# A change to a kernel

A Trainium2 kernel in raw Bass. Each change is traced through the code before it is run; then its result is given, and at the end why.

## The inputs

From the reference program:

~~~python
D_MODEL = 1024
BATCH = 1
SEQ = 256
DEPTH = 1
N_MEM = 256
HEAD_DIM = 64
FOX_HEADS = D_MODEL // HEAD_DIM
FOX_W = FOX_HEADS * HEAD_DIM
SB_HEADS = D_MODEL // HEAD_DIM
SB_W = SB_HEADS * HEAD_DIM
LRU_W = D_MODEL
LRU_BLOCKS = D_MODEL // HEAD_DIM
LRU_BW = LRU_W // LRU_BLOCKS
LRU_CONV = 4
LRU_C = 8.0
MEM_HEADS = 4
MEM_HD = D_MODEL // MEM_HEADS
MEM_W = MEM_HEADS * MEM_HD
N_BRANCH = 4
BRANCH_W = D_MODEL
D_FF = ((8 * D_MODEL // 3 + 255) // 256) * 256
FFN_CONV = 3
Q_BLOCK = 128
EPS = 1e-6
N_IN = 3 * FOX_W + FOX_HEADS + 2 * LRU_W + 3 * SB_W + MEM_W + N_BRANCH * D_MODEL
DEPTH_2 = 2
GRID_W = 64
CTX_LEN = 256
BRANCH_W_2 = 512
NA_HEADS = 8
NA_DH = BRANCH_W_2 // NA_HEADS
NA_WIN_R = 8
NA_WIN_C = 16
DA_HEADS = 4
DA_DH = 64
DA_VD = 2 * DA_DH
DA_QK = DA_HEADS * 2 * DA_DH
GM_GROUPS = 4
GM_CHUNK = 128
GM_GW = BRANCH_W_2 // GM_GROUPS
N_BRANCH_2 = 3
N_EXPERTS = 16
EC_CAPACITY = 2
EXPERT_FF = 1024
ROPE_THETA = 10000.0
ROPE_AXIS = DA_DH // 2
N_MOD = 6
def setup_inputs(seed=0):
    out = dict(first_inputs(seed))
    for name, value in second_inputs(seed + 1).items():
        if name != "x":
            out[name + "_2"] = value
    return out
def setup_inputs(seed=0):
    import zlib
    import numpy as np
    out = dict(_drawn_inputs(seed))
    spreads = {}
    factors = {'attn_norm_g': 5.416,
     'mem_norm_g': 8.0,
     'fox_q_norm_g': 8.0,
     'fox_k_norm_g': 8.0,
     'lru_conv_b': 4.619,
     'lru_b_a': 21.411,
     'lru_b_x': 8.0,
     'mem_q_norm_g': 8.0,
     'mem_k_norm_g': 8.0,
     'b_gate': 8.0,
     'ffn_norm_g': 4.198,
     'ffn_conv_b': 8.0,
     'g_norm1_2': 3.32,
     'g_norm2_2': 4.277,
     'na_rpb_2': 25.742,
     'da_lam_q1_2': 7.172,
     'da_lam_k1_2': 8.0,
     'da_lam_q2_2': 5.335,
     'da_lam_k2_2': 43.196,
     'da_subln_g_2': 25.078,
     'gm_ln_g_2': 5.86,
     'gm_ln_b_2': 8.0,
     'gm_b_s_2': 3.535}
    for name, (base, spread) in spreads.items():
        noise = np.random.default_rng([zlib.crc32(name.encode()), seed]).standard_normal(out[name].shape)
        drawn = base * np.exp(spread * noise) if base else spread * noise
        out[name] = jnp.asarray(drawn.astype(out[name].dtype))
    for name, factor in factors.items():
        out[name] = (out[name] * factor).astype(out[name].dtype)
    return out
~~~

## The kernel

This version passes the check below. Parts that the changes do not touch are left out, as marked.

~~~python
import math
from contextlib import ExitStack
import numpy as np
import concourse.bass as bass
from concourse import mybir
F32 = mybir.dt.float32
F32R = mybir.dt.float32r
ACT = mybir.ActivationFunctionType
ALU = mybir.AluOpType
AX = mybir.AxisListType
P = 128
D = 1024
DC = D // P
T = 256
TT = T // P
HD = 64
# ... lines 17 to 19 left out
LAYERS = 2
# ... lines 21 to 27 left out
EPS = 1e-6
# ... lines 29 to 35 left out
NB = 8
# ... lines 37 to 88 left out
    at = 22 * 4
# ... lines 90 to 100 left out
    for layer in range(LAYERS):
# ... lines 102 to 110 left out
def _block_places(layer):
    oldest = EXPERTS_AT[layer] // 2 % R
    pairs = [f"ring{((oldest + 1) // 2 + j) % 3}" for j in range(3)]
    if layer == 0:
        once, turn = ["hi", "far", *pairs, "near"], ["hi", "far", *pairs]
    else:
        once, turn = [*pairs, "hi", "far", "near", "a1", "spare"], [*pairs, "hi", "far", "a1"]
# ... lines 118 to 129 left out
SPLIT_AT = [p for p in range(PIECES) if RAW[p] == SPLIT]
SPLIT_NO = np.concatenate([[0], np.cumsum(RAW == SPLIT)])
GPS_LOW = np.zeros(PIECES + 64, bool)
def _mark_low():
    split = np.array(SPLIT_AT)
    block = 226
    layer = MIX_PIECES
# ... lines 137 to 140 left out
class Cursor:
# ... lines 142 to 148 left out
        self.turn = 0
# ... lines 150 to 155 left out
    def base(self, kind):
        return self.rounds.get(kind, 0)
# ... lines 158 to 176 left out
        self.ring, self.turn = list(banks), 0
# ... lines 178 to 185 left out
    def bank(self, g=None):
        return self.place(self.g if g is None else g)[0]
    def bank_use(self, k=0, g=None):
        v = self.place(self.g if g is None else g)[1] + k
        return v if self.i is None else v + self.i * self.banks_per
# ... lines 191 to 196 left out
def build(nc, a, out):
    ctx = ExitStack()
    with ctx:
        sb = lambda name, shape: ctx.enter_context(nc.sbuf_tensor(name, shape, F32))
        sem = lambda name: ctx.enter_context(nc.semaphore(name))
# ... lines 202 to 213 left out
        XT = sb("XT", [P, DC, 2 * T])
        par = sb("par", [P, N_PAR])
        MOD = sb("MOD", [P, LAYERS * MODC, 2])
        ada_par = sb("ada_par", [P, LAYERS * MODC + 2 * DC])
# ... lines 218 to 220 left out
        nvar = sb("nvar", [P, 4])
        idle = sb("idle", [P, 2])
        hvar = sb("hvar", [P, 4, 16])
        ps = ctx.enter_context(nc.psum_tensor("ps", [P, 8, 512], F32))
# ... lines 225 to 230 left out
        def p2(name, c=0, n=1):
            lo = PAR2[name][0] + c
            return par[:, lo:lo + n]
        ident = cst("ident")
# ... lines 235 to 238 left out
        def wk(at, *shape):
            n = int(np.prod(shape))
            v = WK[:, at:at + n]
            if len(shape) == 1:
                return v
            names = "abcd"[:len(shape)]
            return v.rearrange(f"p ({' '.join(names)}) -> p {' '.join(names)}",
                               **{x: s for x, s in zip(names[1:], shape[1:])})
# ... lines 247 to 252 left out
        bank_full = [sem(f"bank_full{b}") for b in range(NB)]
        bank_free = [sem(f"bank_free{b}") for b in range(NB)]
        block_landed = {name: sem(f"block_landed_{name}") for name in BLOCK_NAMES}
        second_half_landed = sem("second_half_landed")
        block_used = sem("block_used")
        stage_done = sem("stage_done")
        loads = sem("loads")
# ... lines 260 to 265 stand in the diff
        att_scores = sem("att_scores")
        att_nmax = sem("att_nmax")
        att_read = sem("att_read")
        att_exp = sem("att_exp")
        att_probs = sem("att_probs")
        att_turned = sem("att_turned")
# ... lines 272 to 287 left out
        norm_sd = sem("norm_sd")
# ... lines 289 to 292 left out
        rstd_ready = sem("rstd_ready")
# ... lines 294 to 352 left out
        def barrier(eng, cur):
            if cur.who == "act":
                ahead_of.append(cur.s)
            if cur.who == "pool":
                lows(eng, cur)
            eng.drain().then_inc(stage_done, 1)
            cur.stage += 1
            eng.wait_ge(stage_done, 4 * cur.stage)
        def split_hi(act, cur):
# ... lines 362 to 367 left out
            nc.scalar.activation(piece_hi[:, no % 4, :], ring[:, slot, at:at + PIECE], ACT.Copy).then_inc(hi_done[no % 4], 1)
# ... lines 369 to 399 left out
        def next_piece(eng, cur, n=1):
# ... lines 401 to 452 left out
        def idle_bank(pe, cur, n):
            b, used = cur.next_bank()
            if used:
                pe.wait_ge(bank_free[b], used)
            idle_products(pe, n, ps[:, b, 0:2 * P])
        def bank_parts(pe, cur, parts, turn=False):
            b = cur.bank()
            if cur.taken_before():
                pe.wait_ge(bank_free[b], cur.bank_use())
            for rows, at, n, pairs in parts:
                for k, (l, r) in enumerate(pairs):
                    if turn:
                        last = nc.tensor.transpose(ps[0:rows, b, at:at + n], l, r)
                    else:
                        last = nc.tensor.matmul(ps[0:rows, b, at:at + n], l, r,
                                                start=(k == 0), stop=(k == len(pairs) - 1))
            last.then_inc(bank_full[b], 1)
            cur.g += 1
        def read_bank(eng, cur, mine, op, piece=False):
            b = cur.bank()
            if mine:
                eng.wait_ge(bank_full[b], cur.bank_use(1))
                if piece:
                    eng.sem_inc(piece_used[cur.p % 4], 1)
                op(ps[:, b, :]).then_inc(bank_free[b], 1)
            cur.g += 1
            if piece:
                next_piece(eng, cur)
        def skip_fm(eng, cur, banks, kc=DC):
            for j in range(banks):
                read_bank(eng, cur, False, None, piece=(kc == DC or j % 2 == 1))
        def fm_banks(pe, cur, moving, n, banks, kc=DC, ready=None):
            for c in range(banks):
                b = cur.bank()
                if cur.taken_before():
                    pe.wait_ge(bank_free[b], cur.bank_use())
# ... lines 489 to 498 left out
                last.then_inc(bank_full[b], 1)
# ... lines 500 to 502 left out
        def tm_piece(pe, cur, t0, tt, j):
            banks = [cur.bank(cur.g + m) for m in range(tt)]
            hi, lo = piece_of(pe, cur)
            for m in range(tt):
                if j == 0 and cur.bank_use(0, cur.g + m) > 0:
                    pe.wait_ge(bank_free[banks[m]], cur.bank_use(0, cur.g + m))
# ... lines 509 to 513 left out
                if j == 3:
                    last.then_inc(bank_full[banks[m]], 1)
# ... lines 516 to 522 left out
        def copies(eng, who, cur, dst, banks, n, scale=1.0, func=None, tm=False, first=0, passed=0):
# ... lines 524 to 535 left out
        def split_x_act(act, cur, groups):
            for src_, hi in groups:
                nc.scalar.activation(hi, src_, ACT.Copy).then_inc(x_hi, 1)
# ... lines 539 to 544 left out
        SQ = wk(0, DC, 2 * T)
        RB = wk(4096, 2048)
        HF = SQ
        FG = wk(4608, 4, T)
        def skip_banks(cur, n):
            cur.g += n
# ... lines 551 to 571 left out
        def att_pe(pe, cur, at, also=lambda slot: None, idle_n=(0, 0)):
# ... lines 573 to 589 left out
            def turn(r, j):
# ... lines 591 to 641 left out
        def att_act(act, cur, steps, at, also=lambda slot: None):
# ... lines 643 to 658 left out
            def copy(r, j):
# ... lines 660 to 668 left out
                nc.scalar.activation(dst, src, ACT.Copy).then_inc(att_copied, 1)
            def save(r):
                act.wait_ge(att_y, CREDIT + base + r + 1)
                dst, src = at["save"](r)
                nc.scalar.activation(dst, src, ACT.Copy).then_inc(att_saved, 1)
# ... lines 674 to 693 left out
        def att_dve(dve, cur, steps, at, also=lambda slot: None):
# ... lines 695 to 759 left out
        QT, KT, VT = wk(6400, DC, T), wk(6400 + 2048, DC, T), wk(6400 + 4096, TT, D)
# ... lines 761 to 773 left out
        def turn_in_read(eng, who, cur, tiles, col0, behind=None):
# ... lines 775 to 784 left out
        SQ_TURN, SQ_OUT, SQ_DOWN, SQ_MIX, SQ_BACK = (
            (wk(at, DC, 2 * T), added) for at, added in ((8192, 5), (8192, 7), (1024, 7), (16640, 7), (0, 5)))
        def table(steps, func):
            steps(nc.scalar.activation(idle[:, 1:2], idle[:, 0:1], func))
        def square_act(act, cur, sq, n, c, *written):
            for g in written:
                act.wait_ge(bank_free[cur.bank(g)], cur.bank_use(1, g))
            nc.scalar.activation(sq[0][:, c, 0:n], XT[:, c, 0:n], ACT.Square).then_inc(sq_done, 1)
# ... lines 793 to 801 left out
        def norm_sums_pe(pe, cur, sq, n):
            sq, added = sq
            b, base = cur.bank(), cur.base("norm")
            if cur.taken_before():
                pe.wait_ge(bank_free[b], cur.bank_use())
            order = [*range(added, DC - 2), 0, *range(max(added, DC - 2), DC)]
            for i, c in enumerate(order):
                if c == 0:
                    pe.wait_ge(sq_sum, base + 1)
                else:
                    pe.wait_ge(sq_done, base * DC + c + 1)
                for m in range(n // P):
                    last = nc.tensor.matmul(ps[:, b, 2 * m:2 * m + 2], sq[:, c, m * P:(m + 1) * P], ones[:, 0:2],
                                            start=(i == 0 and m == 0), stop=(i == len(order) - 1 and m == n // P - 1))
            last.then_inc(bank_full[b], 1)
            cur.g += 1
            cur.add("norm", 1)
        def norm_spread_pe(pe, cur, n):
            b = cur.bank()
            if cur.taken_before():
                pe.wait_ge(bank_free[b], cur.bank_use())
            idle_products(pe, 2 if n > T else 3, ps[:, b, 0:2 * P])
            pe.wait_ge(rstd_ready, cur.base("rstd") + 1)
            for m in range(n // P):
                last = nc.tensor.transpose(ps[:, b, m * P:(m + 1) * P], nvar[:, m:m + 1].to_broadcast([P, P]), ident)
            last.then_inc(bank_full[b], 1)
            cur.g += 1
            cur.add("rstd", 1)
        def norm_hi_act(act, cur, c, st, shift, split):
# ... lines 831 to 833 left out
            if split and shift:
                nc.scalar.activation(AH[:, c, tok], HF[:, c, tok], ACT.Identity, bias=shift(c, st)).then_inc(x_hi, 1)
            elif split:
                nc.scalar.activation(AH[:, c, tok], HF[:, c, tok], ACT.Copy).then_inc(x_hi, 1)
            elif shift:
                nc.scalar.activation(HF[:, c, tok], HF[:, c, tok], ACT.Identity, bias=shift(c, st)).then_inc(hf_done, 1)
            cur.add("normed", 1)
            cur.add("x", 1 if split else 0)
        def main_norm_act(act, cur, steps, n, shift=None, split=True, streams=None):
            g = cur.g
            act.wait_ge(bank_free[cur.bank(g)], cur.bank_use(1, g))
            nc.scalar.activation(nvar[:, 0:n // P], nvar[:, 0:n // P], ACT.Sqrt).then_inc(norm_sd, 1)
            skip_banks(cur, 1)
            b = cur.bank()
            act.wait_ge(bank_full[b], cur.bank_use(1))
            if n > T:
                nc.scalar.activation(RB[:, 0:T], ps[:, b, 0:T], ACT.Copy).then_inc(rb_half, 1)
            nc.scalar.activation(RB[:, n - T:n], ps[:, b, n - T:n], ACT.Copy).then_inc(bank_free[b], 1)
            skip_banks(cur, 1)
            for c in range(DC):
                for st in range(streams or n // T):
                    norm_hi_act(act, cur, c, st, shift, split)
        def norm_product_dve(dve, cur, c, st, gain):
            tok = slice(st * T, (st + 1) * T)
            nc.vector.scalar_tensor_tensor(HF[:, c, tok], XT[:, c, tok], gain(c, st), RB[:, tok], ALU.mult, ALU.mult)                .then_inc(normed, 1)
        def norm_low_dve(dve, cur, c, st, shift):
# ... lines 860 to 864 left out
            else:
                nc.vector.tensor_tensor(AL[:, c, tok], HF[:, c, tok], f32(AH[:, c, tok]), ALU.subtract).then_inc(x_lo, 1)
            cur.add("x", 1)
        def main_norm_dve(dve, cur, steps, n, gain, shift=None, split=True, streams=None, between=lambda: None):
            tiles = n // P
            read_bank(dve, cur, True, lambda bank: nc.vector.tensor_scalar(
                nvar[:, 0:tiles], bank[:, 0:2 * tiles].rearrange("p (m t) -> p m t", t=2)[:, :, 0],
                1.0 / D, EPS, ALU.mult, ALU.add))
            dve.wait_ge(norm_sd, cur.base("sd") + 1)
            nc.vector.reciprocal(nvar[:, 0:tiles], nvar[:, 0:tiles]).then_inc(rstd_ready, 1)
            between()
            b, use = cur.bank(), cur.bank_use(1)
            skip_banks(cur, 1)
            if n > T:
                dve.wait_ge(rb_half, cur.base("rb") + 1)
                cur.add("rb", 1)
            else:
                dve.wait_ge(bank_free[b], use)
            streams = range(streams or n // T)
            for c in range(DC):
                for st in streams:
                    norm_product_dve(dve, cur, c, st, gain)
                    if n > T and c == 0 and st == 0:
                        dve.wait_ge(bank_free[b], use)
                if split and c > 0:
                    for st in streams:
                        norm_low_dve(dve, cur, c - 1, st, shift)
            if split:
                for st in streams:
                    norm_low_dve(dve, cur, DC - 1, st, shift)
            cur.add("sd", 1)
# ... lines 896 to 900 left out
        def norm_ready(pe, cur, n, streams=None):
# ... lines 902 to 906 left out
        def first_banks(pe, cur, moving, n, ready):
            gs, pieces = [cur.g + j for j in range(3)], []
            for g in gs:
                if cur.bank_use(0, g) > 0:
                    pe.wait_ge(bank_free[cur.bank(g)], cur.bank_use(0, g))
                pieces.append(piece_of(pe, cur))
            idle_products(pe, 5, ps[:, cur.bank(gs[0]), 0:2 * P])
            for k in range(DC):
                ready(k)
                at = slice(k * P, (k + 1) * P)
                for g, (hi, lo) in zip(gs, pieces):
                    last = three(ps[:, cur.bank(g), 0:n], (hi[:, at], lo[:, at]), moving(k), k == 0, k == DC - 1)
                    if k == DC - 1:
                        last.then_inc(bank_full[cur.bank(g)], 1)
            cur.g += 3
        HEADS_OUT = wk(0, 4, D)
# ... lines 923 to 940 left out
        def head_norm_pe(pe, cur, h, pieces=0, piece=lambda j: None, between=lambda: None, late=None):
            g = cur.g + (TT if pieces else 0)
            b, use = cur.bank(g), cur.bank_use(0, g)
            tiles = [(j, m, m - cols.start, sq) for j, (_, sq, cols, _, _) in enumerate(h["parts"]) for m in range(cols.start, cols.stop)]
            for n, (j, m, at, sq) in enumerate(tiles):
                if n < pieces:
                    piece(n)
                if n == 0:
                    pe.wait_ge(bank_free[b], use)
# ... lines 950 to 954 left out
            last.then_inc(bank_full[b], 1)
# ... lines 956 to 960 left out
            for c in range(h["chunks"]):
                if late and c == ROWS_AHEAD:
                    cur.g = late_banks(cur, g, late)
                if h["width"] < P:
                    rows = lambda m: HEADS_OUT[:, m, c * P:(c + 1) * P]
                else:
                    rows = lambda m: hvar[:, m, c * P // h["width"] * 2:c * P // h["width"] * 2 + 1].to_broadcast([P, P])
# ... lines 968 to 970 left out
        def head_norm_act(act, cur, steps, h, after_squares=lambda: None, ahead=lambda: None, between=lambda: None, late=None):
# ... lines 972 to 977 left out
            act.wait_ge(bank_free[cur.bank()], cur.bank_use(1))
            nc.scalar.activation(r, r, ACT.Sqrt).then_inc(norm_sd, 1)
# ... lines 980 to 984 left out
        def qk_written(eng, cur, behind=0):
            for g in (cur.g - behind - 2, cur.g - behind - 1):
                eng.wait_ge(bank_free[cur.bank(g)], cur.bank_use(1, g))
        def head_norm_dve(dve, cur, steps, h, ahead=lambda: None, between=lambda: None, late=None):
# ... lines 989 to 996 left out
            dve.wait_ge(norm_sd, cur.base("sd") + 1)
# ... lines 998 to 1002 left out
            else:
                nc.vector.reciprocal(r, r).then_inc(norm_r, 1)
# ... lines 1005 to 1028 left out
        def v_pe(pe, cur, kv=0):
# ... lines 1030 to 1042 left out
        def v_read(eng, who, cur, h, passed=0):
# ... lines 1044 to 1052 left out
        def forget_dve(dve, cur, steps):
# ... lines 1054 to 1056 left out
            dve.wait_ge(bank_free[cur.bank(cur.g - 1)], cur.bank_use(1, cur.g - 1))
# ... lines 1058 to 1082 left out
        def fox_pe(pe, cur, also):
# ... lines 1084 to 1092 left out
            def turn(r):
# ... lines 1094 to 1204 left out
        def sb_pe(pe, cur):
# ... lines 1206 to 1215 left out
            def turn(r):
# ... lines 1217 to 1305 left out
        def sb_piece_read(eng, who, cur, i):
            if i < 2 * DC:
                dst, scale = ((QT, HD ** -0.5), (KT, 1.0))[i // DC]
# ... lines 1309 to 1401 left out
        def merge_pe(pe, cur, branches, kc, n, ada=None):
# ... lines 1403 to 1421 left out
        def mix_hi_act(c, n):
            nc.scalar.activation(AH[:, c, 0:n], MIXT[:, c, 0:n], ACT.Copy).then_inc(mix_hi, 1)
# ... lines 1424 to 1429 left out
        def merge_act(act, cur, branches, kc, n, y, bias):
            yh, _ = y_split(kc, n)
            for i in range(branches):
                for h in range(2):
                    act.wait_ge(gate_used, cur.base("merge") + 1 + h + i * 2)
                    if h == 0:
                        nc.scalar.activation(yh, y[:, i, :, 0:n], ACT.Copy).then_inc(y_hi, 1)
# ... lines 1437 to 1445 left out
                    for j in range(4):
                        read_bank(act, cur, False, None, piece=(kc == DC or j % 2 == 1))
                        if last and j > 0:
                            act.wait_ge(bank_free[cur.bank(cur.g - 2)], cur.bank_use(1, cur.g - 2))
                            mix_hi_act(3 + j, n)
            cur.add("merge", 2 * branches + 1)
        def merge_dve(dve, cur, steps, branches, kc, n, y, ada=None):
# ... lines 1453 to 1462 left out
            for i in range(branches):
                dve.wait_ge(y_hi, cur.base("y") + 1 + i)
                nc.vector.tensor_tensor(yl, y[:, i, :, 0:n], f32(yh), ALU.subtract).then_inc(y_lo, 1)
                for h in range(2):
# ... lines 1467 to 1469 left out
                    dve.wait_ge(bank_free[cur.bank(cur.g - 1)], cur.bank_use(1, cur.g - 1))
# ... lines 1471 to 1486 left out
        def out_act(act, cur, n, sq):
            g = cur.g
            act.wait_ge(bank_free[cur.bank(g - 1)], cur.bank_use(1, g - 1))
# ... lines 1490 to 1495 left out
        def out_dve(dve, cur, n, gain=None):
# ... lines 1497 to 1515 left out
        def up_loop(eng, cur, tile_, steps=None, per=0):
# ... lines 1517 to 1527 left out
        def up_dve(dve, cur, steps):
# ... lines 1529 to 1531 left out
            def tile_(n):
# ... lines 1533 to 1537 left out
                for j in range(2):
# ... lines 1539 to 1549 left out
                    dve.wait_ge(bank_full[cur.bank(g)], cur.bank_use(1, g))
# ... lines 1551 to 1568 left out
        def down_read(eng, cur, read, behind=None):
# ... lines 1570 to 1653 left out
        def wide_piece_pe(pe, cur, tt, part):
            hi, lo = piece_of(pe, cur)
            for m in range(tt):
                g = cur.g + m // 2
                if part == 0 and m % 2 == 0 and cur.bank_use(0, g) > 0:
                    pe.wait_ge(bank_free[cur.bank(g)], cur.bank_use(0, g))
# ... lines 1660 to 1664 left out
                if part == 1 and m % 2 == 1:
                    last.then_inc(bank_full[cur.bank(g)], 1)
# ... lines 1667 to 1684 left out
        def rope_pe(pe, cur, i, piece_g):
            x, _, _ = qk3(i, T)
            pe.wait_ge(bank_free[cur.bank(piece_g)], cur.bank_use(1, piece_g))
            bank_parts(pe, cur, [(P, 0, T, [(cst("swap"), x[:, i % BC, 0:T])])])
        def rope_dve(dve, cur, steps, i):
            x = qk3(i, T)[0][:, i % BC, 0:T]
            b, use = cur.bank(), cur.bank_use(1)
            read_bank(dve, cur, True, lambda bank: nc.vector.tensor_tensor(ROT, bank[:, 0:T], cst("sin"), ALU.mult))
            steps(nc.vector.tensor_tensor(x, x, cst("cos"), ALU.mult))
            dve.wait_ge(bank_free[b], use)
# ... lines 1695 to 1703 left out
        def proj3_act(act, cur, slot, nq):
# ... lines 1705 to 1708 left out
            if slot < 2 * BC:
                x, n, scale = qk3(slot, nq)
                copies(act, "act", cur, lambda j: x[:, j, 0:n], 1, n, scale, first=slot % BC)
        def proj3_dve(dve, cur, steps, slot, nq, lam_init):
# ... lines 1713 to 1717 left out
            if slot < 2 * BC:
                x, n, scale = qk3(slot, nq)
# ... lines 1720 to 1743 left out
        def lam_start_dve(dve):
            nc.vector.tensor_tensor(lamp, p2("lam_q", 0, 2), p2("lam_k", 0, 2), ALU.mult).then_inc(lam_prod, 1)
        def lam_dve(dve, cur, steps, lam_init, g):
            dve.wait_ge(bank_free[cur.bank(g)], cur.bank_use(1, g))
# ... lines 1748 to 1756 left out
        def gmlp_pe(pe, cur, tt, layer, lam_init):
# ... lines 1758 to 1769 left out
            for m in range(tt):
                g = cur.g - tt
                pe.wait_ge(bank_free[cur.bank(g)], cur.bank_use(1, g))
                bank_parts(pe, cur, [(P, c * P, P, [(GU[:, m, c * P:(c + 1) * P], ident)]) for c in range(BC)], turn=True)
            cur.add("ln", tt)
        def gmlp_act(act, cur, steps, tt, layer, lam_init):
            for m in range(tt):
                nc.scalar.activation(GV[:, m, :], GV[:, m, :], ACT.Gelu_apprx_tanh).then_inc(gelu_done, 1)
            def after_squares():
# ... lines 1779 to 1782 left out
                nc.scalar.activation(var, var, ACT.Sqrt).then_inc(ln_sd, 1)
            head_norm_act(act, cur, steps, da_norm(tt * P, lam_init), after_squares=after_squares)
            split_ahead(act, cur)
        def gmlp_dve(dve, cur, steps, tt, layer, lam_init):
# ... lines 1787 to 1791 left out
            nc.vector.tensor_scalar(var, var, EPS, None, ALU.add).then_inc(ln_var, 1)
# ... lines 1793 to 1842 left out
        def route_pe(pe, cur, st, ada):
# ... lines 1844 to 1847 left out
            if cur.taken_before():
                pe.wait_ge(bank_free[b], cur.bank_use())
# ... lines 1850 to 1867 left out
            last.then_inc(bank_full[b], 1)
            cur.add("hf", st * DC)
            pe.wait_ge(bank_free[b], logits_read)
# ... lines 1871 to 1907 left out
        def route_act(act, cur, steps, st):
            tt = 2 * st
            skip_banks(cur, 1)
            for i, (m, h) in enumerate(row_order(tt)):
# ... lines 1912 to 1918 left out
                if h == 1:
                    act.wait_ge(bank_free[cur.bank(cur.g - 1)], cur.bank_use(1, cur.g - 1))
                    nc.scalar.activation(H2_HI[:, m, :], H2[m], ACT.Copy).then_inc(h2_hi, 1)
# ... lines 1922 to 1944 left out
        def route_dve(dve, cur, steps, st, ada):
# ... lines 1946 to 1956 left out
            dve.wait_ge(bank_full[cur.bank(g)], cur.bank_use(1, g))
# ... lines 1958 to 1969 left out
            rows = 32 * st
            b, use = cur.bank(), cur.bank_use(1)
            dve.wait_ge(bank_full[b], use)
            row = ps[0:rows, b, 0:T]
            for j in range(CAP // 8):
                steps(nc.vector.max(TOP[0:rows, j, :], row))
                ins = nc.vector.match_replace(LEFT[0:rows, :], TOP[0:rows, j, :], row, -1.0)
                if j == 0:
                    ins.then_inc(bank_free[b], 1)
                    dve.wait_ge(bank_free[b], use)
# ... lines 1980 to 1986 left out
            nc.vector.tensor_scalar(PLACE[0:rows, :], PLACE[0:rows, :], -1.0, None, ALU.add).then_inc(placed, 1)
            if ada:
                ada_dve(dve, cur, 1, 15)
            dve.wait_ge(bank_full[cur.bank()], cur.bank_use(1))
# ... lines 1991 to 1999 left out
            dve.sem_inc(bank_free[cur.bank()], 1)
# ... lines 2001 to 2007 left out
            for b in range(NB):
                dve.wait_ge(bank_full[b], cur.used(b))
# ... lines 2010 to 2087 left out
        def experts_act(act, cur, st, layer):
            e0 = cur.base("moe")
            def save(e):
                act.wait_ge(moe_y, e0 + e + 1)
                for s in range(st):
                    ins = save_expert(e, s, 1, lambda to, of: nc.scalar.activation(to, of, ACT.Copy))
                ins.then_inc(moe_saved[1], 1)
            for e in range(EXPERTS):
# ... lines 2096 to 2105 left out
                nc.scalar.activation(HIDT, ps[:, 4 + e % 2, :].rearrange("p (c s) -> p c s", c=4), ACT.Copy).then_inc(moe_copied, 1)
# ... lines 2107 to 2130 left out
            save(EXPERTS - 1)
            add(EXPERTS - 1)
            cur.add("moe", EXPERTS)
            split_ahead(dve, cur)
        def scatter_pe(pe, cur, st):
            for c in range(DC):
# ... lines 2137 to 2143 stand in the diff
                        tok = slice(s * T, (s + 1) * T)
                        ins = nc.vector.scalar_tensor_tensor(XT[:, c, tok], bank[:, tok], MOD[:, layer * MODC + 5 * DC + c, s:s + 1],
# ... lines 2146 to 2163 stand in the diff
        LOADS["ln"] = [LOADS["par"][l] + 4 for l in range(LAYERS)]
        block = ctx.enter_context(nc.Block())
        ended = []
        OUT_DONE = [17, 25]
        @block.sync
        def _(sp):
            def load(t, j):
                sp.dma_start(ring[:, j, :], a["stream"][one(t)].rearrange("a p w -> (a p) w")).then_inc(landed[j], 16)
            sp.dma_start(const[:, 0:P], a["const"][:, 0:P]).then_inc(first_loads, 16)
            sp.dma_start(XIN_TM[:, 0:2, :], a["x"].rearrange("a (m p) d -> p (a m) d", p=P)).then_inc(first_loads, 16)
            sp.dma_start(XIN_TM[:, 2:4, :], a["mem"].rearrange("a (m p) d -> p (a m) d", p=P)).then_inc(first_loads, 16)
            sp.dma_start(const[:, P:], a["const"][:, P:]).then_inc(const_load, 16)
            for j in range(R):
                load(j, j)
            def one_load(t):
                q = 2 * (t - R) + 1
                sp.wait_ge(piece_used[q % 4], q // 4 + 1)
                load(t, t % R)
            def run(t, end):
                turns = (end - t) // LOAD_TURN
                with sp.Fori(0, turns) as i:
                    for j in range(LOAD_TURN):
                        q = 2 * (t + j - R) + 1
                        sp.wait_ge(piece_used[q % 4], i * (LOAD_TURN // 2) + (q // 4 + 1))
# ... lines 2188 to 2190 left out
            def wait_block_used(layer, b):
                done = EXPERTS * layer + b // EXPERT_BLOCKS
                part = b % EXPERT_BLOCKS // 2
                if b % 2 == 0:
                    sp.wait_ge(block_used, 3 * done + part + 1)
                else:
                    sp.wait_ge((moe_h, moe_g, moe_y)[part], done + 1)
            def wait_ring_used(layer, name):
                for slot in (2 * int(name[4]), 2 * int(name[4]) + 1):
# ... lines 2200 to 2202 left out
                    sp.wait_ge(piece_used[q % 4], q // 4 + 1)
            def load_block(layer, b):
                name = BLOCK_AT[layer][b]
                words = a["blocks"][layer, b]
                if name == "spare":
                    sp.dma_start(spare_context, words[:, 0:WORDS].rearrange("p (k t) -> p k t", k=DC)).then_inc(block_landed[name], 16)
                    sp.dma_start(spare_const, words[:, WORDS:BLOCK]).then_inc(second_half_landed, 16)
                elif halved(layer, b):
                    sp.dma_start(block_place(name)[:, 0:WORDS], words[:, 0:WORDS]).then_inc(block_landed[name], 16)
                    sp.dma_start(block_place(name)[:, WORDS:BLOCK], words[:, WORDS:BLOCK]).then_inc(second_half_landed, 16)
                else:
                    sp.dma_start(block_place(name), words).then_inc(block_landed[name], 16)
            def blocks(layer):
                first = [0, 1, 5, 2, 3, 4] if layer == 0 else [0, 1, 2, 3, 4, 6, 7, 5]
                for b in first:
                    name = BLOCK_AT[layer][b]
                    if name == "hi":
                        sp.wait_ge(stage_done, 4 * OUT_DONE[layer])
                    if name == "near":
                        sp.wait_ge(h2_lo, (4, 6)[layer])
# ... lines 2223 to 2228 left out
            run(R, EXPERTS_AT[0] // 2)
            blocks(0)
            for t in range(EXPERTS_AT[0] // 2, EXPERTS_AT[0] // 2 + R):
                name = f"ring{t % R // 2}"
                wait_block_used(0, max(b for b in range(BLOCKS) if BLOCK_AT[0][b] == name))
# ... lines 2234 to 2239 stand in the diff
            pe.wait_ge(first_loads, 16 * 3)
            turn_in_pe(pe, cur, XIN_TM, range(4))
            pe.wait_ge(const_load, 16)
            norm_sums_pe(pe, cur, SQ_TURN, 2 * T)
            barrier(pe, cur)
            norm_spread_pe(pe, cur, 2 * T)
            qk_pe(pe, cur, ready=norm_ready(pe, cur, 2 * T, streams=1))
            head_norm_pe(pe, cur, fox_norm, 4, lambda j: tm_piece(pe, cur, 0, TT, j),
                         between=lambda: [tm_piece(pe, cur, 0, TT, j) for j in (0, 1)],
                         late=lambda: [tm_piece(pe, cur, 0, TT, j) for j in (2, 3)])
# ... lines 2250 to 2264 left out
            head_norm_pe(pe, cur, mem_norm, 4, lambda j: tm_piece(pe, cur, T, TT, j), between=lambda: v_pe(pe, cur, T))
# ... lines 2266 to 2272 left out
            norm_sums_pe(pe, cur, SQ_OUT, T)
            barrier(pe, cur)
            norm_spread_pe(pe, cur, T)
# ... lines 2276 to 2283 left out
            norm_sums_pe(pe, cur, SQ_DOWN, 2 * T)
            barrier(pe, cur)
            for layer in range(LAYERS):
                n = T if layer == LAYERS - 1 else 2 * T
                norm_spread_pe(pe, cur, 2 * T)
# ... lines 2289 to 2310 left out
                norm_sums_pe(pe, cur, SQ_MIX, n)
                barrier(pe, cur)
                assert cur.stage == OUT_DONE[layer], cur.stage
                norm_spread_pe(pe, cur, n)
                route_pe(pe, cur, n // T, ada=layer == 0)
                barrier(pe, cur)
                cur.set_ring(range(NB))
# ... lines 2318 to 2329 stand in the diff
            cur = Cursor("act")
            steps = Steps(act, act_step)
            turn_in_read(act, "act", cur, range(4), 0, behind=lambda c: square_act(act, cur, SQ_TURN, 2 * T, c - 1, c - 1) if c else None)
            square_act(act, cur, SQ_TURN, 2 * T, DC - 1, DC - 1)
            steps(nc.scalar.activation(idle[:, 0:1], XT[:, 0, 0:1], ACT.Copy, scale=0.0))
            for _ in range(AHEAD):
                split_hi(act, cur)
            table(steps, ACT.Sqrt)
            barrier(act, cur)
            main_norm_act(act, cur, steps, 2 * T, streams=1)
            qk_read(act, "act", cur, beside=lambda c: norm_hi_act(act, cur, c, 1, None, True), behind=lambda: None,
                    forget=lambda: skip_banks(cur, 1), gates=lambda: forget_act(act, cur, steps))
# ... lines 2342 to 2348 left out
            nc.scalar.activation(CS[:, :, 0:2], ada_par[:, LAYERS * MODC:].rearrange("p (k s) -> p k s", k=DC), ACT.Silu)\
                .then_inc(cs_ready, 1)
            table(steps, ACT.Exp)
# ... lines 2352 to 2365 left out
            table(steps, ACT.Exp)
            barrier(act, cur)
            att_act(act, cur, steps, mem_att)
            table(steps, ACT.Sigmoid)
# ... lines 2370 to 2374 left out
            table(steps, ACT.Sqrt)
            barrier(act, cur)
            main_norm_act(act, cur, steps, T)
# ... lines 2378 to 2381 left out
            table(steps, ACT.Sqrt)
            barrier(act, cur)
            for layer in range(LAYERS):
                n = T if layer == LAYERS - 1 else 2 * T
                shift = lambda c, s: MOD[:, layer * MODC + c, s:s + 1]
                main_norm_act(act, cur, steps, 2 * T, shift=shift)
                proj2_read(act, "act", cur, n)
                table(steps, ACT.Exp)
# ... lines 2390 to 2405 left out
                table(steps, ACT.Sigmoid)
# ... lines 2407 to 2410 left out
                table(steps, ACT.Sqrt)
                cur.set_ring(range(6) if layer == 0 else range(NB))
                barrier(act, cur)
                main_norm_act(act, cur, steps, n, shift=lambda c, s: MOD[:, layer * MODC + 3 * DC + c, s:s + 1], split=False)
                table(steps, ACT.Exp)
                route_act(act, cur, steps, n // T)
                barrier(act, cur)
# ... lines 2418 to 2435 stand in the diff
            steps = Steps(dve, dve_step)
            turn_in_read(dve, "dve", cur, range(4), 0)
            barrier(dve, cur)
            def first_lows():
                for _ in range(AHEAD):
                    split_lo(dve, cur)
            gain = lambda c, s: p1("attn_g" if s == 0 else "mem_g", c)
            main_norm_dve(dve, cur, steps, 2 * T, gain, streams=1, between=first_lows)
            qk_read(dve, "dve", cur, beside=lambda c: second_chunk_dve(dve, cur, c, gain, None),
                    behind=lambda: second_chunk_dve(dve, cur, DC, gain, None),
# ... lines 2446 to 2470 left out
            main_norm_dve(dve, cur, steps, T, lambda c, s: p1("ffn_g", c))
# ... lines 2472 to 2478 left out
            for layer in range(LAYERS):
                n = T if layer == LAYERS - 1 else 2 * T
                lam_init = 0.8 - 0.6 * float(np.exp(-0.3 * layer))
                gain, shift = lambda c, s: gmod[:, c, s:s + 1], lambda c, s: MOD[:, layer * MODC + c, s:s + 1]
                main_norm_dve(dve, cur, steps, 2 * T, gain, shift=shift)
# ... lines 2484 to 2509 left out
                main_norm_dve(dve, cur, steps, n, lambda c, s: gmod[:, c, s:s + 1], split=False)
                if layer == 0:
                    ada_dve(dve, cur, 1, 8)
                route_dve(dve, cur, steps, n // T, ada=layer == 0)
                barrier(dve, cur)
# ... lines 2515 to 2529 stand in the diff
        def _(pool):
            cur = Cursor("pool")
            steps = Steps(pool, pool_step)
            for signal in looped:
                pool.sem_inc(signal, CREDIT)
# ... lines 2535 to 2562 left out
            for layer in range(LAYERS):
                n = T if layer == LAYERS - 1 else 2 * T
# ... lines 2565 to 2586 left out
                route_pool(pool, cur, n // T)
                barrier(pool, cur)
                n_loads += 4
                if layer < LAYERS - 1:
                    pool.dma_start(par[:, 0:N_PAR2], a["par2"][layer + 1]).then_inc(loads, 16)
                    n_loads += 1
# ... lines 2593 to 2601 stand in the diff
def _rows(w):
    return w.reshape(-1, P, w.shape[1]).transpose(1, 0, 2)
def _stream(x):
    parts = []
    blocks = np.zeros((LAYERS, BLOCKS, P, BLOCK), np.float32)
    def put(w):
# ... lines 2608 to 2626 left out
    f0 = 3 * D + HEADS
    g0 = f0 + 6 * D
    fm(w_in, 0, 2 * D)
    tm(w_in, 2 * D, 3 * D)
    fm(w_in, f0, f0 + 2 * D)
    fm(w_in, f0 + 2 * D, f0 + 4 * D)
    tm(w_in, f0 + 4 * D, f0 + 5 * D)
    fm(x["w_mem_kv"][0], 0, D)
    fm(w_in, f0 + 5 * D, f0 + 6 * D)
    tm(x["w_mem_kv"][0], D, 2 * D)
    for n in range(4):
        for h in range(2):
            for j, w, at in ((0, w_in, g0 + n * D), (1, w_in, g0 + n * D), (2, x["w_branch"][0, n], 0), (3, x["w_branch"][0, n], 0)):
# ... lines 2640 to 2642 left out
    fm(x["w_out"][0], 0, D)
# ... lines 2644 to 2646 left out
    fm(x["w_down"][0], 0, D)
    for l in range(LAYERS):
        w = x["w_in_2"][l]
        for at, f in ((0, fm), (4, fm), (1, tm), (5, fm), (2, fm), (3, wide), (7, wide), (6, wide)):
# ... lines 2651 to 2654 left out
        for n in range(3):
            for h in range(2):
                lo = 8 * BW + n * D + h * 512
# ... lines 2658 to 2660 left out
        fm(x["w_out_2"][l], 0, D)
# ... lines 2662 to 2664 left out
        for e in range(EXPERTS):
            for i, name in enumerate(("w_e1_2", "w_e3_2", "w_e2_2")):
# ... lines 2667 to 2671 left out
    at = 0
# ... lines 2673 to 2774 left out
~~~

## The check

Each version is built for the chip and then run in the instruction-level simulator with its race detector on. The run must end, and the outputs must be finite and agree with the reference within bounds. A version can fail by a data race, a semaphore race, a deadlock, NaN or inf, wrong values, a read of memory that it has not written, or a refusal by the build. The simulator fills memory that was never written with NaN and refuses most reads of bytes that still belong to an earlier tile. The race detector takes semaphore waits and drains, with what follows from them, as order. Queue order serves between TensorE's matmuls and transposes, except in the row-tile case below; on another engine it does not order a compute instruction's write after an earlier compute instruction's read, whatever the distance. It also counts as data races, when nothing orders them, two engines on one PSUM bank and 32-partition quadrant, reads included; two matmuls from different row tiles of one tiling mode into one bank and quadrant; and two Pool instructions in which different Q7 cores both read or both write the same 16 partitions, the cores being counted from each operand's start partition. A wait on an engine's compute instruction covers its earlier compute instructions. Most reads of SBUF or PSUM bytes last written under another tensor's name are refused, padding included.

## Change 1, to the kernel above

~~~diff
--- before.py
+++ after.py
@@ -260,6 +260,9 @@
         first_loads = sem("first_loads")
         const_load = sem("const_load")
         stored = sem("stored")
+        gained = sem("gained")
+        rows_act = sem("rows_act")
+        rows_dve = sem("rows_dve")
         act_step = sem("act_step")
         dve_step = sem("dve_step")
         pool_step = sem("pool_step")
@@ -2137,7 +2140,7 @@
                 bank_parts(pe, cur, [(P, s * T, T, [(YE[:, s, 1, c * P:(c + 1) * P], GT[:, s, 3, :])])
                                      for s in range(st)])
             cur.add("back", 24)
-        def scatter_dve(dve, cur, st, layer):
+        def scatter_dve(dve, cur, st, layer, behind=lambda c: None):
             for c in range(DC):
                 def op(bank, c=c):
                     for s in range(st):
@@ -2146,18 +2149,53 @@
                                                              XT[:, c, tok], ALU.mult, ALU.add)
                     return ins
                 read_bank(dve, cur, True, op)
+                behind(c)
             cur.add("back", 24)
         OUT = wk(8192, TT, D)
-        def turn_out_pe(pe, cur):
+        GAINED = wk(4096, DC, T)
+        NORMS = 3 + 2 * LAYERS
+        def turn_out_pe(pe, cur, h):
+            pe.wait_ge(gained, 4 * (h + 1))
             for m in range(TT):
-                for h in range(2):
-                    bank_parts(pe, cur, [(P, c * P, P, [(HF[:, 4 * h + c, m * P:(m + 1) * P], ident)])
-                                         for c in range(4)], turn=True)
-        def turn_out_act(act, cur):
-            for m in range(TT):
-                for h in range(2):
-                    read_bank(act, cur, True, lambda bank, m=m, h=h: nc.scalar.activation(
-                        OUT[:, m, h * 512:(h + 1) * 512], bank, ACT.Copy))
+                bank_parts(pe, cur, [(P, c * P, P, [(GAINED[:, 4 * h + c, m * P:(m + 1) * P], ident)])
+                                     for c in range(4)], turn=True)
+        def gain_dve(dve, c, g, cur):
+            dve.wait_ge(bank_free[cur.bank(g)], cur.bank_use(1, g))
+            nc.vector.tensor_scalar(GAINED[:, c, :], XT[:, c, 0:T], p2("g_final", c), None, ALU.mult).then_inc(gained, 1)
+        def final_dve(dve, cur):
+            g0 = cur.g
+            def behind(c):
+                if c > 0:
+                    gain_dve(dve, c - 1, g0 + c - 1, cur)
+            scatter_dve(dve, cur, 1, LAYERS - 1, behind)
+            gain_dve(dve, DC - 1, cur.g - 1, cur)
+            g = cur.g
+            skip_banks(cur, 5)
+            b, use = cur.bank(g + 2), cur.bank_use(1, g + 2)
+            dve.wait_ge(bank_full[b], use)
+            nc.vector.tensor_scalar(nvar[:, 0:TT], ps[:, b, 0:2 * TT].rearrange("p (m t) -> p m t", t=2)[:, :, 0],
+                                    1.0 / D, EPS, ALU.mult, ALU.add).then_inc(bank_free[b], 1)
+            dve.wait_ge(norm_sd, NORMS)
+            nc.vector.reciprocal(nvar[:, 0:TT], nvar[:, 0:TT]).then_inc(rstd_ready, 1)
+            dve.wait_ge(rstd_ready, NORMS)
+            for h, at in enumerate((g + 1, g + 4)):
+                dve.wait_ge(bank_full[cur.bank(at)], cur.bank_use(1, at))
+                nc.vector.tensor_scalar(OUT[:, 1, h * 512:(h + 1) * 512], ps[:, cur.bank(at), :], nvar[:, 1:2], None,
+                                        ALU.mult).then_inc(rows_dve, 1)
+        def final_act(act, cur, steps):
+            for c in range(DC):
+                skip_banks(cur, 1)
+                square_act(act, cur, SQ_BACK, T, c, cur.g - 1)
+            table(steps, ACT.Sqrt)
+            g = cur.g
+            skip_banks(cur, 5)
+            act.wait_ge(bank_free[cur.bank(g + 2)], cur.bank_use(1, g + 2))
+            nc.scalar.activation(nvar[:, 0:TT], nvar[:, 0:TT], ACT.Sqrt).then_inc(norm_sd, 1)
+            act.wait_ge(rstd_ready, NORMS)
+            for h, at in enumerate((g, g + 3)):
+                act.wait_ge(bank_full[cur.bank(at)], cur.bank_use(1, at))
+                nc.scalar.activation(OUT[:, 0, h * 512:(h + 1) * 512], ps[:, cur.bank(at), :], ACT.Copy,
+                                     scale=nvar[:, 0:1]).then_inc(rows_act, 1)
         LOADS = {"start": 1, "cum_out": 2, "cum_in": 4, "lru_w": 5, "ctx": 6}
         LOADS["par"] = [7 + 5 * l for l in range(LAYERS)]
         LOADS["nab"] = [LOADS["par"][l] + 1 for l in range(LAYERS)]
@@ -2234,6 +2272,12 @@
                 one_load(t)
             run(EXPERTS_AT[0] // 2 + R, EXPERTS_AT[1] // 2)
             blocks(1)
+            rows = out.rearrange("a (m p) d -> p (a m) d", p=P)
+            sp.wait_ge(rows_act, 2)
+            sp.dma_start(rows[:, 0, :], OUT[:, 0, :]).then_inc(stored, 16)
+            sp.wait_ge(rows_dve, 2)
+            sp.dma_start(rows[:, 1, :], OUT[:, 1, :]).then_inc(stored, 16)
+            sp.wait_ge(stored, 32)
         @block.tensor
         def _(pe):
             cur = Cursor("pe")
@@ -2318,12 +2362,13 @@
                 experts_pe(pe, cur, n // T, layer)
                 barrier(pe, cur)
                 scatter_pe(pe, cur, n // T)
-                norm_sums_pe(pe, cur, SQ_BACK, n)
-                barrier(pe, cur)
-            norm_spread_pe(pe, cur, T)
-            barrier(pe, cur)
-            turn_out_pe(pe, cur)
-            barrier(pe, cur)
+                if layer == LAYERS - 1:
+                    turn_out_pe(pe, cur, 0)
+                    norm_sums_pe(pe, cur, SQ_BACK, n)
+                    turn_out_pe(pe, cur, 1)
+                else:
+                    norm_sums_pe(pe, cur, SQ_BACK, n)
+                    barrier(pe, cur)
             ended.append((cur.stage, cur.p, cur.g))
         @block.scalar
         def _(act):
@@ -2418,18 +2463,15 @@
                 cur.set_ring(range(NB))
                 experts_act(act, cur, n // T, layer)
                 barrier(act, cur)
-                for c in range(DC):
-                    skip_banks(cur, 1)
-                    square_act(act, cur, SQ_BACK, n, c, cur.g - 1)
-                table(steps, ACT.Sqrt)
-                barrier(act, cur)
-            main_norm_act(act, cur, steps, T, split=False)
-            barrier(act, cur)
-            turn_out_act(act, cur)
-            barrier(act, cur)
+                if layer == LAYERS - 1:
+                    final_act(act, cur, steps)
+                else:
+                    for c in range(DC):
+                        skip_banks(cur, 1)
+                        square_act(act, cur, SQ_BACK, n, c, cur.g - 1)
+                    table(steps, ACT.Sqrt)
+                    barrier(act, cur)
             ended.append((cur.stage, cur.p, cur.g))
-            act.dma_start(out.rearrange("a (m p) d -> p (a m) d", p=P), OUT).then_inc(stored, 16)
-            act.wait_ge(stored, 16)
         @block.vector
         def _(dve):
             cur = Cursor("dve")
@@ -2515,15 +2557,13 @@
                 cur.set_ring(range(NB))
                 experts_dve(dve, cur, n // T, layer)
                 barrier(dve, cur)
-                scatter_dve(dve, cur, n // T, layer)
-                if layer + 1 < LAYERS:
+                if layer == LAYERS - 1:
+                    final_dve(dve, cur)
+                else:
+                    scatter_dve(dve, cur, n // T, layer)
                     dve.wait_ge(loads, 16 * LOADS["par"][layer + 1])
                     gmod_dve(dve, steps, "g1", 6 * (layer + 1) + 1)
-                barrier(dve, cur)
-            main_norm_dve(dve, cur, steps, T, lambda c, s: p2("g_final", c), split=False)
-            barrier(dve, cur)
-            skip_banks(cur, 4)
-            barrier(dve, cur)
+                    barrier(dve, cur)
             ended.append((cur.stage, cur.p, cur.g))
             assert len(set(ended)) == 1, ended
         @block.gpsimd
@@ -2593,9 +2633,8 @@
                     pool.wait_ge(loads, 16 * n_loads)
                 barrier(pool, cur)
                 squares_pool(pool, cur, steps, SQ_BACK, n)
-                barrier(pool, cur)
-            barrier(pool, cur)
-            barrier(pool, cur)
+                if layer < LAYERS - 1:
+                    barrier(pool, cur)
             assert cur.stage == ended[0][0], (cur.stage, ended)
 def _chunks(v):
     return v.reshape(-1, P).T
~~~

### Trace

1. The diff in order.
- Semaphores `gained`, `rows_act` and `rows_dve` are added.
- `scatter_dve` gains a hook `behind(c)`, called after each bank read.
- `GAINED = wk(4096, DC, T)` takes WK words 4096 to 6143. `OUT` keeps words 8192 to 10239. `NORMS = 3 + 2 * LAYERS` = 7.
- `turn_out_pe(h)` turns one half of `GAINED` into two banks after `gained >= 4(h+1)`.
- `gain_dve`, `final_dve` and `final_act` replace the last main norm. They use `nvar[:, 0:2]`, `norm_sd`, `rstd_ready`, five banks g to g+4, and `OUT` rows 0 (ACT) and 1 (DVE).
- SP stores the two row tiles and waits `stored >= 32`.
- PE, ACT, DVE and Pool lose the last layer's closing barriers, the last spread and the turn-out phase.

2. Bank numbering. With the ring at 8 banks, scatter takes eight uses on all engines. PE then takes g, g+1 (turn 0; m=0,1), g+2 (norm sums), and g+3, g+4 (turn 1). ACT reads g and g+3, which are m=0 for h=0 and 1. DVE reads g+1 and g+4, which are m=1, and the sums in g+2. Each side advances 8 + 5, so `cur.g` agrees in `ended`. The last barrier of all four engines is the one after the experts, so the stages agree as well. Banks g, g+1, g+3 and g+4 get no `bank_free` afterwards, and none is taken again.

3. Can the phase stall? Turn 0 needs `gained >= 4`. Gains 0 to 3 come from DVE behind scatter reads 1 to 4, whose banks PE fills before turn 0. The sums need `sq_done` from ACT and `sq_sum` from Pool, and ACT's squares wait only on scatter's `bank_free`. Turn 1 needs `gained >= 8`, where the eighth gain comes right after scatter. DVE then waits `bank_full` of g+2, and PE reaches the sums without needing g to be read. No cycle appears.

4. Is `GAINED` safe while scatter runs? `SQ_BACK` covers words 0 to 4095, so the squares do not meet it. Each gain waits for its own scatter's `bank_free`, so XT chunk c has landed. `PE` reads it after the `gained` wait. Where `YE` and `GT` lie is left out, so overlap with scatter's operands cannot be decided here.

5. The `nvar` chain, link by link:
- DVE: `tensor_scalar(nvar[:, 0:TT], ...).then_inc(bank_free[b], 1)`.
- ACT: waits that `bank_free` use, then `activation(nvar..., ACT.Sqrt).then_inc(norm_sd, 1)`.
- DVE: `dve.wait_ge(norm_sd, NORMS)`, then `reciprocal(nvar, nvar).then_inc(rstd_ready, 1)`.
- ACT and DVE: wait `rstd_ready >= NORMS`, then read `nvar` as scale or scalar.
The question is whether 7 is the right count for each semaphore.

6. `rstd_ready` is incremented in `main_norm_dve`. Its uses before the end are the attention norm (1), the FFN norm (2), then two main norms per layer (3, 4 and 5, 6). The head norms use `norm_r` in the printed `else` branch. `norm_spread_pe` adds "rstd" at exactly those six places. The final reciprocal is the 7th, so `rstd_ready >= 7` is met by it and by nothing earlier.

7. `norm_sd` has a second source. `head_norm_act` contains, at function level, `nc.scalar.activation(r, r, ACT.Sqrt).then_inc(norm_sd, 1)`, and `head_norm_dve` waits `norm_sd` at `cur.base("sd") + 1`, the same base as the main norm. Head norms run for `fox_norm`, `mem_norm` (both printed on PE), and `da_norm` through `gmlp_act`. Counting in order: attention 1, fox 2, mem 3, FFN 4; layer 0: main 5, da 6, second main 7; layer 1: main 8, da 9, second main 10. Some ACT calls are in omitted lines, but a single head norm beside the six main norms already brings the count to 7 before the final phase. The final Sqrt makes it 11.

8. Does the void wait matter? When DVE reaches `wait_ge(norm_sd, 7)` the semaphore stands at 10, so the wait passes at once. DVE goes from `tensor_scalar` writing `nvar` straight to `reciprocal` reading and writing the same two columns. ACT's Sqrt starts when `tensor_scalar` completes, through `bank_free`. It reads and writes these columns as well. Nothing orders Sqrt against the reciprocal: ACT waits for `rstd_ready` only after the Sqrt is issued, and DVE's next wait is on its own `rstd_ready`. The removed `main_norm_dve` call had used `cur.base("sd") + 1` = 11, which did name this Sqrt.

9. There is a second effect in the same place: the reciprocal reads what the preceding DVE instruction wrote with no effective wait. The Trainium skill's VectorE page says the DRAIN does not make a same-engine read-after-write safe, and that a semaphore or an intervening op removes the stale read. Step 8 stands without it.

10. Remaining places. DVE's row reads wait `rstd_ready >= 7`, which covers its own reciprocal. With the early reciprocal, DVE's `OUT` write also reads `nvar[:, 1:2]` unordered against ACT's Sqrt write. `OUT` writes follow `bank_full` of turned banks, behind PE's scatter. SP waits two row increments for each tile, and `stored >= 32` is the full count of both stores. A VectorE PSUM read with a `[P, 1]` scalar and an ACT scale from SBUF are both legal. The g+2 read follows `bank_full`, so no two engines meet in a bank.

11. Weighing. The `norm_sd` threshold of 7 is stale on every schedule, leaving ACT's Sqrt and DVE's reciprocal unordered on `nvar[:, 0:2]`. Wrong scales could follow, but the race detector should report the unordered accesses first. Nothing printed points to an earlier build refusal or a deadlock. The forecast is a data race on `nvar`.

Verdict before the run: it fails with a data race (chance of passing: 4 in 100).

### Result

The version failed with a data race.

~~~text
RaceCondition: Single-core race (core 0)
READ(nvar) without proper synchronization with prior op WRITE(nvar) which is DVE instruction #1517, but this READ is only synchronized with DVE instructions through #1514.
Prior Instruction I-21715 : DVE TensorScalarPtr wait:S[bank_full2]>=64 out=[dt.float32@nvar_set:[[4, 128], [1, 2]]] in=[dt.float32@ps_set+1024:[[4096, 128], [2, 2]], 0.0009765625, 0.000001] op0=AluOpType.mult reverse0=False op1=AluOpType.add reverse1=False apply_transpose=False is_tensor_scalar_addr=False is_scalar_tensor_tensor=False is_tensor_tensor_scan=False negate_second_output=False  update:S[bank_free2]++1
Current Instruction I-21717 : DVE Reciprocal wait:S[norm_sd]>=7 out=[dt.float32@nvar_set:[[4, 128], [1, 2]]] in=[dt.float32@nvar_set:[[4, 128], [1, 2]]]  update:S[rstd_ready]++1
  F
~~~

## Trying a fix

Steps 7 and 8 found this fault. The Reciprocal carries `norm_sd>=7`, which earlier square roots already meet, so DVE is synchronised only through #1514 while #1517 wrote `nvar`. The wait must count the final Sqrt, as `cur.base("sd") + 1` in the removed call did.

~~~diff
--- before.py
+++ after.py
@@ -2176,5 +2176,5 @@
             nc.vector.tensor_scalar(nvar[:, 0:TT], ps[:, b, 0:2 * TT].rearrange("p (m t) -> p m t", t=2)[:, :, 0],
                                     1.0 / D, EPS, ALU.mult, ALU.add).then_inc(bank_free[b], 1)
-            dve.wait_ge(norm_sd, NORMS)
+            dve.wait_ge(norm_sd, cur.base("sd") + 1)
             nc.vector.reciprocal(nvar[:, 0:TT], nvar[:, 0:TT]).then_inc(rstd_ready, 1)
             dve.wait_ge(rstd_ready, NORMS)
~~~

The base counts head norms as well as main norms, so only the final Sqrt can meet the new wait. That Sqrt follows `tensor_scalar` through `bank_free`, which orders both pairs on `nvar`. `rstd_ready` keeps `NORMS`: six main norms precede the final reciprocal. No cycle arises, because ACT waits for `rstd_ready` only after the Sqrt. The remaining risk is a hidden overlap of `GAINED` or `OUT` with left-out WK views, or a later fault in the row phase. Chance of passing: 88 in 100.

The patched version passed the check.

The pass confirms that the relative wait names the final Sqrt and that no fault hidden behind the first one shows in the check; the patched version was not run on a chip. It cures the fault with one threshold and keeps the whole change. The wait adds no order beyond what the data need. That `cur.base("sd")` also counts head norms rests on left-out lines, though the pass bears it out.

## Why change 1 failed

The deciding rule is the check's own: DVE queue order alone does not cover a read after a write, so the reciprocal needs a wait that covers the write by `tensor_scalar`. A wait that only the final Sqrt can meet does so, because that Sqrt waits for the `bank_free` increment of `tensor_scalar`. It also puts the Sqrt before the reciprocal, which the values need. Before the change, `main_norm_dve` protected these lines with `cur.base("sd") + 1`.

A chip could be harmed too. The Trainium skill's VectorE page reports stale same-engine reads with no semaphore between the two instructions. By the code, the reciprocal can also run before or during ACT's Sqrt on the same columns.

The trace in hindsight. Steps 6 to 8 decided it and hold. Step 9 described the pair that the message names, DVE's `tensor_scalar` write and its reciprocal read. Steps 8 and 11 put the Sqrt against the reciprocal first; that race has the same cause, but the message does not report it. The exact 10 rests partly on left-out `head_norm_act` calls, as step 7 said; one head norm already suffices. Step 4 left the place of `YE` and `GT` open; the patched version, whose `GAINED` is unchanged, settles that for the checker.

To carry over. When a relative wait such as `cur.base("sd") + 1` is replaced by a constant, count every instruction that increments that semaphore, helpers of other phases included. A count that fits one semaphore of a chain, here `rstd_ready`, need not fit its neighbour `norm_sd`.
